# A change to a kernel

A Trainium2 kernel in raw Bass. Each change is traced through the code before it is run; then its result is given, and at the end why.

## The inputs

From the reference program:

~~~python
D_MODEL = 1024
BATCH = 1
SEQ = 1024
DEPTH = 2
DEC_BATCH = 8
DEC_SEQ = 4
PAST_LEN = 256
PAGE_SIZE = 128
N_META = 16
N_A_LAYERS = DEPTH // 2
N_B_LAYERS = DEPTH - N_A_LAYERS
CONV_WIDTH = 3
N_HEADS = 16
HEAD_DIM = D_MODEL // N_HEADS
ATTN_DIM = N_HEADS * HEAD_DIM
D_FF = 4 * D_MODEL
Q_BLOCK = 128
RMS_EPS = 1e-6
FORGET_BIAS = 3.0
NEG_INF = -1e30
kernel_name = "yoco_shortconv_fox_decoder_step"
_drawn_inputs = setup_inputs
def setup_inputs(seed: int = 0) -> dict:
    key = jax.random.key(seed)
    ks = jax.random.split(key, 26)
    f32 = jnp.float32
    n_pages = PAST_LEN // PAGE_SIZE
    n_used = DEC_BATCH * n_pages
    n_pool = (5 * n_used + 3) // 4
    def nrm(k, shape, scale):
        return scale * jax.random.normal(k, shape, f32)
    return {
        "x_prompt": nrm(ks[0], (BATCH, SEQ, D_MODEL), 1.0),
        "x_sample": nrm(ks[1], (DEC_BATCH, DEC_SEQ, D_MODEL), 1.0),
        "cache_k": nrm(ks[2], (n_pool, PAGE_SIZE, N_HEADS, HEAD_DIM), 1.0),
        "cache_v": nrm(ks[3], (n_pool, PAGE_SIZE, N_HEADS, HEAD_DIM), 1.0),
        "cache_logf": jax.nn.log_sigmoid(FORGET_BIAS + nrm(ks[4], (n_pool, PAGE_SIZE, N_HEADS), 1.0)),
        "state_conv": nrm(ks[5], (N_A_LAYERS, DEC_BATCH, CONV_WIDTH - 1, D_MODEL), 1.0),
        "page_table": jax.random.permutation(ks[6], n_pool)[:n_used].reshape(DEC_BATCH, n_pages).astype(jnp.int32),
        "meta_tokens": nrm(ks[7], (N_META, D_MODEL), 1.0),
        "norm_mix": 1.0 + nrm(ks[8], (DEPTH, D_MODEL), 0.02),
        "norm_mlp": 1.0 + nrm(ks[9], (DEPTH, D_MODEL), 0.02),
        "conv_w_in": nrm(ks[10], (N_A_LAYERS, D_MODEL, 3 * D_MODEL), D_MODEL ** -0.5),
        "conv_w": nrm(ks[11], (N_A_LAYERS, CONV_WIDTH, D_MODEL), CONV_WIDTH ** -0.5),
        "conv_w_out": nrm(ks[12], (N_A_LAYERS, D_MODEL, D_MODEL), D_MODEL ** -0.5),
        "norm_kv": 1.0 + nrm(ks[13], (D_MODEL,), 0.02),
        "w_kv": nrm(ks[14], (D_MODEL, 2 * ATTN_DIM), D_MODEL ** -0.5),
        "k_norm": 1.0 + nrm(ks[15], (HEAD_DIM,), 0.02),
        "w_f": nrm(ks[16], (D_MODEL, N_HEADS), 0.5 * D_MODEL ** -0.5),
        "b_f": FORGET_BIAS + nrm(ks[17], (N_HEADS,), 0.1),
        "w_q": nrm(ks[18], (N_B_LAYERS, D_MODEL, ATTN_DIM), D_MODEL ** -0.5),
        "q_norm": 1.0 + nrm(ks[19], (N_B_LAYERS, HEAD_DIM), 0.02),
        "w_o": nrm(ks[20], (N_B_LAYERS, ATTN_DIM, D_MODEL), ATTN_DIM ** -0.5),
        "mlp_w1": nrm(ks[21], (DEPTH, D_MODEL, D_FF), D_MODEL ** -0.5),
        "mlp_w2": nrm(ks[22], (DEPTH, D_FF, D_MODEL), D_FF ** -0.5),
    }
def setup_inputs(seed=0):
    import zlib
    import numpy as np
    out = dict(_drawn_inputs(seed))
    spreads = {}
    factors = {'norm_mlp': 2.736, 'norm_kv': 2.733, 'k_norm': 8.193, 'q_norm': 8.0, 'cache_logf': 16.632}
    for name, (base, spread) in spreads.items():
        noise = np.random.default_rng([zlib.crc32(name.encode()), seed]).standard_normal(out[name].shape)
        drawn = base * np.exp(spread * noise) if base else spread * noise
        out[name] = __import__('jax').numpy.asarray(drawn.astype(out[name].dtype))
    for name, factor in factors.items():
        out[name] = (out[name] * factor).astype(out[name].dtype)
    return out
~~~

## The kernel

This version passes the check below. Parts that the changes do not touch are left out, as marked.

~~~python
from contextlib import ExitStack
import numpy as np
import concourse.bass as bass
from concourse import mybir
F32 = mybir.dt.float32
F32R = mybir.dt.float32r
I32 = mybir.dt.int32
ALU = mybir.AluOpType
ACT = mybir.ActivationFunctionType
P = 128
D = 1024
KC = D // P
# ... lines 13 to 16 left out
NS = DB * DQ
TOK = NPR + NS
G = 3
GW = 358
T = G * GW
# ... lines 22 to 25 left out
NT = 9
# ... lines 27 to 35 left out
U_V = U_K + KC
U_Q = U_V + KC
U_O = U_Q + KC
U_OS = U_O + KC
# ... lines 40 to 66 left out
    for _ in range(NGR - 1):
# ... lines 68 to 116 left out
AX_Q = AX_LF + 1
# ... lines 118 to 125 left out
GROUPS = [
# ... lines 127 to 135 left out
WIDE = [(2, 384), (2, 384), (2, 384), (1, 384), (2, 272), (2, 272), (2, 272), (1, 416)]
PAIRED = {(0, 2): 128, (3, 5): 128, (7, 7): 144}
NG = len(GROUPS)
# ... lines 139 to 149 left out
USE_AT = [(0, 1), (2, 3), (4, 5), (6, 7), (8, 9), (10, 11), (12, 13), (14,)]
USE_AT_FIRST = [(), (0, 1, 2), (3, 4, 5), (6, 7)] + USE_AT[4:]
NORM_HEAD, NORM_BANK, NORM_USE = 1, 5, 13
# ... lines 153 to 158 stand in the diff
SETS = 3
def max_rows(i):
    return (0, TAIL) if i == 0 else (TAIL + P * (i - 1), P)
KEYS = PAST + NS
# ... lines 163 to 165 left out
def trunk(nc, a, out):
    ctx = ExitStack()
    with ctx:
        at = [nc.sbuf_base + (-nc.sbuf_base) % 32]
        def place(name, shape, dt=F32, offset=None):
            size = 4 * int(np.prod(shape[1:]))
            size += -size % 32
            if offset is None:
                offset = at[0]
                at[0] += size
            return nc.alloc_sbuf_tensor_at(name, shape, dt, offset=offset), offset + size
        ACC, _ = place("acc", [P, KC, T])
        hid0 = at[0]
        HH, hid1 = place("hid_hi", [P, KC, T], F32R)
        HL, _ = place("hid_lo", [P, KC, T], F32R)
# ... lines 181 to 195 left out
        QS, _ = place("q_all", [P, KC, T], offset=hid1)
        IN, _ = place("tokens_in", [P, NT, D], offset=hid0)
        raw0 = at[0]
        RAW, wh0 = place("w_raw", [P, 2, KC, P])
        WH, wl0 = place("w_hi", [P, 2, KC, P], F32R)
        WL, _ = place("w_lo", [P, 2, KC, P], F32R)
        IDR, _ = place("ident", [P, P], F32R)
        ident = IDR[:, :].bitcast(F32)
        ones0 = at[0]
        ones, _ = place("ones", [P, P], F32R)
        MASK, _ = place("mask", [P, P], F32R, offset=ones0)
        heads0 = at[0]
        heads1, _ = place("ones_per_head", [P, P], F32R)
        vecs, _ = place("vectors", [P, N_VEC])
        epst, _ = place("eps", [P, 1])
        lf0 = at[0]
        LF, _ = place("gate_logits", [NH, T])
        CST, cst1 = place("conv_states", [P, KC, DB * (CW - 1)], offset=lf0)
        UL, _ = place("conv_last", [P, KC, (DB + 1) * (CW - 1)], offset=cst1)
        VIN, _ = place("vectors_in", [N_VEC, P], offset=lf0 + 1088)
        att0 = at[0]
        XH, _ = place("x_hi", [P, KC, T], F32R)
        XL, _ = place("x_lo", [P, KC, T], F32R)
        R, _ = place("rms_inv", [P, T])
        t10 = at[0]
        T1, t1e = place("t1", [P, T])
        t20 = at[0]
        T2, _ = place("t2", [P, T + 16])
        T1R, _ = place("t1_r", [P, T], F32R, offset=t10)
        T2R, _ = place("t2_r", [P, T], F32R, offset=t20)
        kw0 = at[0]
        KW, kwe = place("k_work", [P, 2, T])
        TSQ, o = place("token_squares", [P, NT], offset=kw0 + 4 * T + 24)
        TRI, _ = place("token_rms_inv", [P, NT], offset=o)
        ot0 = at[0]
        OT, _ = place("out_tiles", [P, NT, P])
        att1 = at[0]
        SQ = {}
        for half, offset in ((U_K, hid1), (U_Q, ot0)):
# ... lines 235 to 238 left out
        STI, _ = place("states_in", [DB * (CW - 1), D], offset=kw0)
        CO, _ = place("conv_out", [(DB + 1) * (CW - 1), D], offset=kw0)
        YO, _ = place("y_out", [P, NT, D], offset=att0)
        WFR, o = place("wf_raw", [P, KC, NH], offset=kwe)
        WFX, o = place("wf_hi_lo", [P, KC, 3 * NH], F32R, offset=o)
        BF, _ = place("b_f", [NH, 1], offset=att1)
        PTAB, o = place("page_ids", [1, DB * NPAGE], I32, offset=att1 + 32)
        NMR, o = place("row_max", [P, 2, NT], F32R, offset=o)
        TRI2, _ = place("token_rms_inv2", [P, NT], offset=o)
# ... lines 248 to 274 left out
        HS, HS_R = zip(*[both(f"h_op{i}", [P, 4, HALF], x) for i, x in enumerate(H_AT)])
# ... lines 276 to 281 left out
        W_HI0, _ = place("w_op_first_hi", [P, 4, 512], F32R, offset=H_AT[7])
# ... lines 283 to 299 left out
        LFX, _ = place("gate_logits_lo", [NH, T], offset=hid1 + slot * 2)
        LT, _ = place("logf_tiles", [P, NT, NH], offset=hid1 + slot * 5)
        MASKF, _ = place("mask_f32", [P, P], offset=hid1 + slot * 5 + 1024)
# ... lines 303 to 308 left out
        C8, _ = place("minus_8_sums", [NH, NPR], offset=hid1 + slot * 6)
        CH8, _ = place("sums_8_hi", [NH, NPR], F32R, offset=hid1 + slot * 4)
        CL8, _ = place("sums_8_lo", [NH, NPR], F32R, offset=hid1 + slot * 7 - 128)
# ... lines 312 to 323 left out
        VH = put("v_hi", [P, 2, NT, P], F32R)
        VL = put("v_lo", [P, 2, NT, P], F32R)
        PF = put("probs_f32", [P, 2, 768])
        PBH = put("probs_hi", [P, HI_RING, 768], F32R)
        PBL = put("probs_lo", [P, HI_RING, 768], F32R)
# ... lines 329 to 336 left out
        VRAW = put("v_raw", [P, NT, P])
# ... lines 338 to 347 left out
        VN, _ = place("v_new", [3 * NS, D], offset=decode_end[0])
# ... lines 349 to 372 left out
        MW, _ = place("mask_wide", [HQ, NH, DQ], offset=heads0 + 128)
# ... lines 374 to 381 left out
        def banks(x):
            return x.rearrange("p (g w) -> p g w", g=G)
# ... lines 384 to 389 left out
        unit_done, unit_read = sem("unit_done"), sem("unit_read")
        aux_done, aux_read = sem("aux_done"), sem("aux_read")
        const_ready, zero_ready, heads_zero = sem("const_ready"), sem("zero_ready"), sem("heads_zero")
        x_free = sem("x_free")
# ... lines 394 to 426 left out
        m_init, v_zero, vo_ones, inv_done, o_fin = sem("m_init"), sem("v_zero"), sem("vo_ones"), sem("inv_done"), sem("o_fin")
# ... lines 428 to 440 left out
        def ge(eng, s, value):
            if not isinstance(value, (int, np.integer)) or value > 0:
                eng.wait_ge(s, value)
        wait_value = {}
        def ge_apart(eng, s, value):
            if not isinstance(value, (int, np.integer)):
                if eng not in wait_value:
                    wait_value[eng] = eng.alloc_register("wait_value")
                eng.reg_add(wait_value[eng], value, 0)
                eng.wait_ge(const_ready, 1)
                eng.wait_ge(s, wait_value[eng])
            else:
                ge(eng, s, value)
# ... lines 454 to 467 left out
        def round_unit(c, i=0, stride=2):
# ... lines 469 to 472 left out
            ge(act, unit_done, u - 1)
            act.activation(WH[:, s], RAW[:, s], ACT.Copy).then_inc(w_hi, 1)
        def cut_unit(c, i=0, stride=2):
            if isinstance(i, int) and c + stride * i >= N_UNITS:
                return
            u, s = c + stride * i, c % 2
# ... lines 479 to 498 stand in the diff
        def result(c):
            return PS[:, G * (c % 2):G * (c % 2) + G, 0:GW]
        def residual_hi(split, m):
            act.activation(XH[:, m], ACC[:, m], ACT.Copy,
                           scale=vecs[:, bass.ds(SPLITS[split] + m, 1)]).then_inc(x_hi, 1)
        def residual_lo(split, m):
            dve.wait_ge(x_hi, 8 * SPLIT_AT[split] + m + 1)
            dve.scalar_tensor_tensor(XL[:, m], ACC[:, m], vecs[:, bass.ds(SPLITS[split] + m, 1)],
                                     XH[:, m].bitcast(F32), ALU.mult, ALU.subtract).then_inc(x_lo, 1)
# ... lines 508 to 510 left out
        def first_lo(part, m):
            a, b = FIRST_PARTS[part]
            dve.wait_ge(x_hi, KC * part + m + 1)
            dve.scalar_tensor_tensor(XL[:, m, a:b], ACC[:, m, a:b], vecs[:, m:m + 1], XH[:, m, a:b].bitcast(F32),
                                     ALU.mult, ALU.subtract).then_inc(x_lo, 1)
# ... lines 516 to 521 left out
        def column_sums(first, weights, wait, hi=None, groups=range(G)):
# ... lines 523 to 542 left out
        def rms_column_root(s):
            n = AX_ST[s]
            act.wait_ge(aux_done, n + 1)
            sums = PS[:, 6 + n % 2, 0:2 * NT].rearrange("p (t x) -> p t x", x=2)[:, :, 0]
            act.activation(TRI2[:, 0:NT - 1], sums[:, 0:NT - 1], ACT.Sqrt, scale=1.0 / D, bias=epst[:, 0:1])\
               .then_inc(t_root, 1)
            act.activation(TRI2[0:LAST, NT - 1:NT], sums[0:LAST, NT - 1:NT], ACT.Sqrt, scale=1.0 / D,
# ... lines 550 to 564 left out
        def rms_rows(first):
            for g in range(G):
                n, w = first + g, min(512, TOK - 512 * g)
                act.wait_ge(aux_done, n + 1)
                act.activation(R[:, 512 * g:512 * g + w], PS[:, 6 + n % 2, 0:w], ACT.Copy).then_inc(aux_read, 1)
        def x_ready(split):
            return lambda k: pe.wait_ge(x_lo, 8 * SPLIT_AT[split] + k + 1)
        def turn_tokens(par, n, groups):
            for g in groups:
                pe_bank = 6 + (n[0] + g) % 2
                ge_apart(pe, aux_read, n[1] + g - 1)
                for t in range(4 * g, min(4 * g + 4, NT)):
                    tok, rows = sides(t)
                    mm = pe.transpose(PS[0:rows, pe_bank, P * (t % 4):P * (t % 4) + P],
                                      KW[:, par, tok:tok + rows], ident[:, :])
# ... lines 580 to 607 left out
        def load_a(w, Q, b, i):
            for j, to in enumerate((("a11", "a12"), ("a21", "a22"))[i]):
# ... lines 610 to 640 left out
        def product(Q, n, l=0, first=False):
# ... lines 642 to 650 left out
            else:
                pe.wait_ge(unit_read, U_F[l] + (2 if n else 1))
# ... lines 653 to 833 left out
        def relu_scaled(B, q):
            h = QUARTERS[q][1]
            dve.wait_ge(m_read, NREAD * B + (1, 4, 6, 7)[q])
            dve.scalar_tensor_tensor(UB[USLOT[q]], UB[USLOT[q]], 0.0, half(R, h), ALU.max, ALU.mult).then_inc(u_fin, 1)
        READS = (("c11", 3, 2), ("u2", 4, 3), ("u3", 5, 0), ("c22", 5, 1), ("u4", 5, 1), ("c21", 6, 2), ("c12", 7, 3))
        NREAD = len(READS)
        def u_sum(B, x):
            name, product_no, p = READS[x - 1]
            dve.wait_ge(m_done, NPROD * B + product_no)
            if x < 3:
# ... lines 844 to 846 left out
                other = U2
            else:
                dve.wait_ge(m_read, NREAD * B + x - (1 if x < 6 else 2))
                other = U2 if x in (3, 5, 7) else U3
# ... lines 851 to 859 left out
            dve.tensor_tensor(two(to), pair(p), two(other), ALU.add).then_inc(m_read, 1)
        def ax(first, stride, i):
            return (first, first + stride * i)
        def halves(hh):
            return slice(HD * hh, HD * hh + HD), slice(HD - HD * hh, P - HD * hh)
# ... lines 865 to 878 left out
        def max_logits(h, u):
# ... lines 880 to 894 left out
            elif x == "M":
                for j, i in enumerate(FIRST_KEYS):
# ... lines 897 to 956 left out
        def logits(t):
# ... lines 958 to 967 left out
            for c, j, q0, w, keys, bank, col in GROUPS[g]:
                diagonal, paired = q0 == P * j, (g, j) in PAIRED or (g, j + 1) in PAIRED
                b, k = 2 * (t % 2) + bank, slice(P * j, P * j + keys)
                mm = pe.matmul(PS[0:keys, b, col:col + w], ck[:, k], qa[:, q0:q0 + w], start=(g, j) not in PAIRED,
                               stop=False)
                mm = pe.matmul(PS[0:keys, b, col:col + w], DK[hh][:, k], QB[hh][:, q0:q0 + w], start=False,
# ... lines 974 to 977 left out
                elif diagonal and not paired:
                    mm = pe.matmul(PS[0:keys, b, col:col + keys], MASK[:, 0:keys], IDR[:, 0:keys], start=False,
                                   stop=True)
            mm.then_inc(st_done, 1)
        def wide(x, t):
            nb, w = WIDE[t % NG]
            return x[:, 0:nb * w].rearrange("p (b w) -> p b w", b=nb)
        def wide_logits(t):
            nb, w = WIDE[t % NG]
            return PS[:, 2 * (t % 2):2 * (t % 2) + nb, 0:w]
        def exp_logits(t):
            h, g = divmod(t, NG)
            act.wait_ge(st_done, t + 1)
            ge(act, l_done, ops_done(t - 2))
            act.activation(wide(PF[:, t % 2], t), wide_logits(t), ACT.Exp, scale=SCALE).then_inc(e_done, 1)
            if g == NG - 1:
                act.activation(PF8[0:TAIL, h % 2], PS[0:TAIL, 2 * (t % 2) + 1, 0:TAIL], ACT.Exp, scale=SCALE)\
                   .then_inc(e_done, 1)
            ge(act, pv_done, t - 2)
            act.activation(wide(PBH[:, t % HI_RING], t), wide_logits(t), ACT.Exp, scale=SCALE).then_inc(h_done, 1)
            if g == NG - 1:
                act.activation(P8H[0:TAIL, h % 2], PS[0:TAIL, 2 * (t % 2) + 1, 0:TAIL], ACT.Exp, scale=SCALE)\
                   .then_inc(h_done, 1)
        def probs_lo(t):
            h, g = divmod(t, NG)
            dve.wait_ge(e_done, ops_done(t))
# ... lines 1004 to 1010 stand in the diff
                                  ALU.subtract).then_inc(l_done, 1)
        def v_raw(m):
            return VRAW if m else OT
        def values_hi(h):
            m, hh = head(h)
            own, _ = halves(hh)
            act.wait_ge(v_loaded, 32 * (m + 1))
            ge(act, pv_done, NG * (h - 1))
            act.activation(VH[:, hh, :, own], v_raw(m)[:, :, own], ACT.Copy).then_inc(v_hi, 1)
        def values_lo(h):
            m, hh = head(h)
            own, _ = halves(hh)
            dve.wait_ge(v_hi, h + 1)
            dve.tensor_tensor(VL[:, hh, :, own], v_raw(m)[:, :, own], VH[:, hh, :, own].bitcast(F32), ALU.subtract)\
               .then_inc(v_lo, 1)
        def weigh_values(t, uses=()):
            h, g = divmod(t, NG)
            _, hh = head(h)
            if g == 0:
                pe.wait_ge(v_lo, h + 1)
            if g == 0 or CHUNK_OF[g] != CHUNK_OF[g - 1]:
                ge(pe, acc_free, 3 * h + CHUNK_OF[g] - 1)
# ... lines 1033 to 1039 stand in the diff
                pe.matmul(to, VH[:, hh, j], ph, start=(j == 0), stop=False)
                pe.matmul(to, VL[:, hh, j], ph, start=False, stop=False)
                mm = pe.matmul(to, VH[:, hh, j], pl, start=False, stop=last)
                done = j == GROUPS[g][-1][1]
# ... lines 1044 to 1063 left out
        def divide(h):
            m, hh = head(h)
            own, _ = halves(hh)
            dve.wait_ge(inv_loaded[hh], 16 * (m + 1))
            dve.tensor_tensor(QS[own, m, 0:NPR], OS[own, hh], INV[own, :], ALU.mult).then_inc(o_fin, 1)
# ... lines 1069 to 1104 left out
        def d_queries_lo(b):
# ... lines 1106 to 1109 left out
            dve.scalar_tensor_tensor(CSL[:, :], CS[:, b], -1.0 / SCALE, CSH[:, :].bitcast(F32),
                                     ALU.mult, ALU.subtract).then_inc(qc_lo, 1)
# ... lines 1112 to 1148 left out
        def d_norm(b):
# ... lines 1150 to 1153 left out
            dve.tensor_scalar(SD[:, KEYS:KEYS + NS], SD[:, PAST:KEYS], DST[:, 2, c:c + 1], None, ALU.mult).then_inc(dn_done, 1)
            dve.tensor_scalar(SD[:, KEYS + NS:KEYS + 2 * NS], SD[:, PAST:KEYS], DST[:, 2, c:c + 1], None, ALU.mult)\
               .then_inc(dn_done, 1)
            dve.wait_ge(dn_done, 4 * b + 3)
            dve.tensor_scalar(SD[:, 0:KEYS], SD[:, 0:KEYS], DST[:, 2, c:c + 1], None, ALU.mult).then_inc(dn_done, 1)
        def ps_probs():
            return PS[:, D_ROWS, KEYS:KEYS + (NPAGE + 1) * HQ]
        def d_turn_probs(b):
            ge(pe, dp_used, 2 * b)
            pe.wait_ge(dn_done, 4 * b + 4)
            for g in range(NPAGE + 1):
                keys = min(P, KEYS + 2 * NS - P * g)
# ... lines 1166 to 1251 left out
        def staged_free(eng, n):
            if n == 2 * KC - 1:
                eng.wait_ge(st_kept[0], 32 * KC)
            elif n < 2 * KC - 2:
                ge(eng, st_kept[n % 2], 32 * (n // 2))
        def attention_loaders(stage_out):
# ... lines 1258 to 1284 left out
            def load_inverse(h):
                m, hh = head(h)
                own, _ = halves(hh)
# ... lines 1288 to 1292 left out
            def attention_loads():
                for c in range(2):
                    load_unit(a["w_o"][0], 0, P * c, U_O + c)
# ... lines 1296 to 1298 left out
                sp.wait_ge(v_zero, 1)
# ... lines 1300 to 1303 left out
                sp.wait_ge(unit_done, U_O)
                sp.wait_ge(v_zero, 2)
# ... lines 1306 to 1325 left out
            def load_o(n):
                load_unit(a["w_o"][0], 0, P * (n % KC), U_O + n)
# ... lines 1328 to 1378 left out
            pool.wait_ge(ext_ready, 4 * n + 4)
        def wide_mask(n):
            pool.memset(WIDE_MASK[n][:, :], 0.0).then_inc(p_const, 1)
# ... lines 1382 to 1387 stand in the diff
            extend(0)
            pool.memset(MASKF[:, :], 0.0).then_inc(p_const, 1)
            pool.wait_ge(p_const, 1)
# ... lines 1391 to 1393 left out
            pool.wait_ge(c_stored, 32)
            wide_mask(0)
            pool.wait_ge(st_kept[0], 32 * (KC - 1))
# ... lines 1397 to 1407 stand in the diff
            extend(2)
            pool.wait_ge(v_lo, HEADS)
            pool.wait_ge(st_done, NG * (HEADS - 1))
# ... lines 1411 to 1422 left out
                               pattern=[[-DQ, NH], [0, DQ]], channel_multiplier=1).then_inc(d_const, 1)
            pool.wait_ge(d_mask, DB + 1)
            for b in range(DB):
# ... lines 1426 to 1436 stand in the diff
                if g == 1 and NORM_HEAD < h <= NORM_HEAD + G:
                    root(AX_Q + 3 * (KC - 1) + h - NORM_HEAD - 1, NORM_BANK, h - NORM_HEAD - 1)
                h, g = divmod(t - 1, NG)
# ... lines 1440 to 1453 left out
                if t == NG + 3:
                    act.wait_ge(v_lo, 2)
                    square(U_Q, KC - 1, 0)
                if t == NG + 4:
                    square(U_Q, KC - 1, 1)
# ... lines 1459 to 1461 left out
                if t == 3 * NG + 3:
                    round_unit(U_O + 1)
# ... lines 1464 to 1468 left out
                if g == 2 and h < HEADS - 1:
                    values_hi(h + 1)
# ... lines 1471 to 1502 left out
            for n in range(1, DB):
# ... lines 1504 to 1506 left out
                if n <= 3:
                    round_unit(U_O + n + 1)
# ... lines 1509 to 1514 left out
                if 3 < n < DB - 1:
                    round_unit(U_O + n + 1)
# ... lines 1517 to 1523 left out
            round_unit(U_O + DB)
# ... lines 1525 to 1528 left out
            round_unit(U_O + DB + 1)
# ... lines 1530 to 1536 left out
            act.activation(EX[:, :], EXF[:, :], ACT.Copy).then_inc(ex_ready, 1)
        def past_copy(g):
            act.wait_ge(past_done, g + 1)
            act.activation(CS[:, 2 * g:2 * g + 2, 0:PAST],
# ... lines 1541 to 1549 stand in the diff
                    probs_lo(t + 1)
                if h + 1 < HEADS:
                    for u in uses_at(h)[g]:
                        reduce_max(h + 1, u)
                        if h > 1 and u == 0:
                            divide(h - 2)
                    if t == 4:
                        dve.wait_ge(vo_ones, 4)
                    if g == 4:
                        values_lo(h + 1)
# ... lines 1560 to 1563 left out
                if t == NG + 5:
                    head_lo(U_Q, 2 * KC - 1, 1)
                if t == 2 * NG + 5:
                    stage_lo(2 * KC - 2, QS[:, KC - 2, 0:NPR])
                if t == 3 * NG + 5:
                    cut_unit(U_O + 1)
# ... lines 1570 to 1610 left out
            for n in range(1, DB):
# ... lines 1612 to 1618 left out
                else:
                    if n <= 3:
                        add_prompt(n - 1)
                        cut_unit(U_O + n + 1)
                    if n > 5:
                        add_prompt(n - 2)
                        cut_unit(U_O + n)
# ... lines 1626 to 1629 left out
                if n == 1:
                    cut_unit(U_O + 2)
                d_values_lo(n)
                if n == 4:
                    add_prompt(3)
                    cut_unit(U_O + 5)
# ... lines 1636 to 1645 left out
            cut_unit(U_O + DB)
# ... lines 1647 to 1651 left out
            cut_unit(U_O + DB + 1)
        def tail_ones():
            for hh in range(2):
                _, other = halves(hh)
                dve.memset(VH[:, hh, NT - 1, other].bitcast(F32), 0.0).then_inc(v_zero, 1)
            dve.memset(P8H[:, :, :].bitcast(F32), 0.0).then_inc(v_zero, 1)
            dve.memset(P8L[:, :, :].bitcast(F32), 0.0).then_inc(v_zero, 1)
            dve.wait_ge(v_zero, 6)
            for hh in range(2):
                _, other = halves(hh)
                dve.memset(VH[0:LASTP, hh, NT - 1, other].bitcast(F32), 1.0).then_inc(v_zero, 1)
# ... lines 1663 to 1669 left out
        def past_scan(b):
            dve.wait_ge(past_kept, 6)
            dve.tensor_tensor_scan(CS[:, b], heads1[0:NH, 0:1].bitcast(F32).to_broadcast([NH, KEYS]), CS[:, b],
                                   0.0, ALU.mult, ALU.add).then_inc(d_sums, 1)
        def add_prompt(n):
            dve.wait_ge(unit_done, U_O + n + 1)
            s = n % 2
            dve.tensor_tensor(banks(ACC[:, n])[:, 0:2], PS[:, 2 * s:2 * s + 2, 0:GW], banks(ACC[:, n])[:, 0:2], ALU.add)\
               .then_inc(unit_read, 1)
        def first_max(n, k=0):
            if k == 0:
                pe.wait_ge(p_round, 1)
                pe.wait_ge(m_init, 2)
                pe.wait_ge(aux_read, AX_Q + 3 * n)
            max_logits(0, FIRST_USES[n][k])
        def late_norm(g):
# ... lines 1686 to 1689 left out
            pe.matmul(PS[:, NORM_BANK, 0:GW], heads1[:, :], SQ[U_Q][1][1][:, c], start=True, stop=False)
# ... lines 1691 to 1693 left out
        def uses_of(h, g):
            at = [[] for _ in GROUPS[g]]
            if h + 1 < HEADS:
                for k, u in enumerate(u for u in uses_at(h)[g] if u != USE_AHEAD.get(g + 1) and u != USE_AHEAD.get(g)):
                    at[min(2 * k if h > 0 and g == 0 else k, len(at) - 1)].append((h + 1, u))
            if g == NG - 1 and NORM_HEAD <= h < NORM_HEAD + G:
                at[1].append(h - NORM_HEAD)
            if g == 0 and h > 0:
                at[0].insert(0, (h, NUSE - 1))
            return at
# ... lines 1704 to 1706 left out
        def first_logits():
            pe.wait_ge(unit_read, U_O - 1)
            logits(0)
        def attention_tensor():
# ... lines 1711 to 1717 stand in the diff
                if h == HEADS - 1 and g == 2:
                    past_turn(0)
                    past_turn(1)
                if h == HEADS - 1 and g == 4:
# ... lines 1722 to 1727 stand in the diff
                use_ahead(h, g)
                weigh_values(t, uses_of(h, g))
            for u in range(KC):
                unit(U_O + u, hi=HH, lo=HL, ready=o_ready if u == 0 else None,
                     mid={k: decode_step(KC * u + k) for k in range(KC)}, groups=(0, 1), bank=lambda s, g: 2 * s + g)
        def decode_step(at):
            def f():
                n, p = divmod(at, SLOT)
                if n < DB and p in TURN_AT[n]:
                    d_turn_keys(n, TURN_AT[n][p])
                if p == (2 if n < DB else 3) and 1 <= n <= DB:
                    d_turn_probs(n - 1)
                if p == 4 and 1 <= n <= DB:
                    d_weigh(n - 1, 0)
                    d_weigh(n - 1, 1)
                    if n < DB:
                        d_turn_keys(n, 3)
                if p == 6 and 1 <= n <= DB:
                    d_turn_out(n - 1)
                if p == 6 and n < DB:
                    d_logits(n)
# ... lines 1749 to 1783 left out
        def y_scalar():
            for j, (kind, c, t) in enumerate(Y_TASKS):
# ... lines 1786 to 1796 left out
        def store_y():
            y, ys = out["y_prompt"][0], out["y_sample"].rearrange("b t d -> (b t) d")
            stores = 0
            for j, (kind, c, t) in enumerate(Y_TASKS):
# ... lines 1801 to 1973 left out
        def _(scalar):
# ... lines 1975 to 2044 left out
            def f_hidden(l, k):
                act.wait_ge(unit_read, U_F[l] + k + 1)
# ... lines 2047 to 2075 left out
            def mlp(l):
                s, Q0 = F_NORM[l], NQ * l
                rms_split_hi(s)
                act.wait_ge(unit_done, U_F[l])
# ... lines 2080 to 2091 left out
                act.wait_ge(unit_done, U_F[l] + 1)
# ... lines 2093 to 2096 left out
                act.wait_ge(unit_done, U_F[l] + 2)
# ... lines 2098 to 2120 left out
            for m in range(KC):
                round_unit(U_OUT + m + 2)
                act.wait_ge(unit_read, U_OUT + m + 1)
# ... lines 2124 to 2139 left out
            for m in range(1, KC):
                ge(act, x_ssq, 8 + m - 1)
                act.activation(KW[:, m % 2], ACC[:, m], ACT.Square).then_inc(x_sq, 1)
# ... lines 2143 to 2146 left out
            def head_square(u0, n, part):
                z = n if u0 == U_K else KC + n
                if part == 0:
                    act.wait_ge(unit_read, u0 + n + 1)
                    ge(act, z_fin, z - 1)
                    act.activation(SQ[u0][n % 2][0][:, :], KW[:, n % 2], ACT.Square).then_inc(z_sq, 1)
                else:
                    ge(act, z_fin, z)
                    act.activation(T2R[:, :], KW[:, n % 2], ACT.Square).then_inc(z_hi, 1)
# ... lines 2156 to 2178 left out
            def copy_k(n):
                stage_hi(n, KW[:, n % 2, 0:NPR])
                act.activation(KSS[:, n], KW[:, n % 2, NPR:TOK], ACT.Copy).then_inc(ks_kept, 1)
# ... lines 2182 to 2212 left out
            for m in range(KC):
                if m == 3:
                    keep_v(i, 0)
                if m < KC - 1:
                    act.wait_ge(x_free, m + 1)
                else:
                    act.wait_ge(unit_done, U_Q)
# ... lines 2220 to 2253 left out
            for m in range(KC):
                if m < KC - 1:
                    round_unit(U_OS + m + 2)
                act.wait_ge(unit_read, U_OS + m + 1)
# ... lines 2258 to 2264 left out
        def _(vector):
# ... lines 2266 to 2272 left out
            dve.memset(R[:, TOK:T], 1.0).then_inc(t_ssq, 1)
# ... lines 2274 to 2298 left out
            def scaled(c, i, stride, to, by):
                u = c + stride * i
                dve.wait_ge(unit_done, u + 1)
                dve.tensor_tensor(banks(to), result(c), banks(by), ALU.mult).then_inc(unit_read, 1)
# ... lines 2303 to 2307 left out
            def mixer(i, first=False):
                for m2 in range(2):
# ... lines 2310 to 2315 left out
                    dve.wait_ge(unit_read, c + 6 * i + 1)
                    cut_unit(c + 3, i, 6)
                    scaled(c + 1, i, 6, T1[:, :], T1[:, :])
                    dve.wait_ge(unit_read, c + 1 + 6 * i + 1)
                    dve.tensor_tensor(UP[:, CW - 1:CW - 1 + NPR], T1P, RP, ALU.mult).then_inc(u_ready, 1)
                    dve.tensor_tensor(US[:, :, CW - 1:], T1S, RS, ALU.mult).then_inc(u_ready, 1)
# ... lines 2322 to 2328 left out
                    for j in range(CW):
# ... lines 2330 to 2333 left out
                        for to, x in src:
                            if j == 0:
                                dve.tensor_scalar(to, x, tap, None, ALU.mult).then_inc(conv_step, 1)
# ... lines 2337 to 2342 left out
                    dve.wait_ge(unit_read, c + 2 + 6 * i + 1)
                    dve.tensor_tensor(T1[:, :], T1[:, :], R[:, :], ALU.mult).then_inc(h_raw, 1)
# ... lines 2345 to 2348 left out
            def add_residual(c, i, m):
                u = c + 2 * i
                dve.wait_ge(unit_done, u + 1)
                dve.tensor_tensor(banks(ACC[:, m]), result(c), banks(ACC[:, m]), ALU.add).then_inc(unit_read, 1)
            def add_squares(f, m):
                dve.wait_ge(x_sq, (KC - 1) * f + m)
                dve.wait_ge(x_ssq, KC * f + m)
                dve.tensor_tensor(T2[:, 0:T], T2[:, 0:T], KW[:, m % 2], ALU.add).then_inc(x_ssq, 1)
# ... lines 2357 to 2386 left out
            def f_relu(l, k):
                dve.wait_ge(unit_done, U_F[l] + k + 1)
# ... lines 2389 to 2393 left out
                dve.scalar_tensor_tensor(banks(T1[:, :]), result(U_F[l] + k), 0.0, banks(R[:, :]), ALU.max, ALU.mult)\
                   .then_inc(unit_read, 1)
# ... lines 2396 to 2430 left out
            def mlp(l, with_last=None):
                s, Q0 = F_NORM[l], NQ * l
                rms_split_lo(s)
                dve.wait_ge(unit_done, U_F[l])
                dve.wait_ge(unit_read, U_F[l])
                if l:
                    dve.memset(R[:, TOK:T], 1.0).then_inc(t_ssq, 1)
# ... lines 2438 to 2450 left out
                dve.wait_ge(unit_done, U_F[l] + 1)
# ... lines 2452 to 2544 left out
            dve.memset(R[:, TOK:T], 1.0).then_inc(t_ssq, 1)
# ... lines 2546 to 2559 left out
            def head_fin(n, par, gain, to):
                dve.wait_ge(z_inv, n + 1)
                dve.scalar_tensor_tensor(to, KW[:, par], vecs[:, gain:gain + 1], T2[:, 0:T],
                                         ALU.mult, ALU.mult).then_inc(z_fin, 1)
# ... lines 2564 to 2572 left out
            for n in range(KC):
# ... lines 2574 to 2581 left out
                scaled(U_K + n, 0, 2, KW[:, n % 2], R[:, :])
                if n:
                    head_fin(n - 1, 1 - n % 2, G_KN, KW[:, 1 - n % 2])
                head_lo(U_K, n, n % 2)
                if n:
                    stage_lo(n - 1, KW[:, 1 - n % 2, 0:NPR])
                    cut_unit(U_K + n + 2)
            head_fin(KC - 1, 1, G_KN, KW[:, 1])
            cut_unit(U_V + 2)
            keys_kept(KC - 2)
            scaled(U_V, 0, 2, KW[:, 0], R[:, :])
            stage_lo(KC - 1, KW[:, 1, 0:NPR])
            cut_unit(U_V + 3)
            keys_kept(KC - 1)
            scaled(U_V + 1, 0, 2, KW[:, 1], R[:, :])
# ... lines 2597 to 2601 left out
            dve.tensor_tensor(Z[:, :], LF[:, :], R[0:NH, :], ALU.mult).then_inc(gate_step, 1)
# ... lines 2603 to 2605 left out
            dve.scalar_tensor_tensor(ZN[:, :], Z[:, :], -1.0, Z[:, :], ALU.mult, ALU.min).then_inc(gate_step, 1)
# ... lines 2607 to 2615 left out
            with dve.Fori(1, KC // 2 - 1) as i:
                for c in range(2):
                    cut_unit(U_V + c + 2, i)
                    dve.wait_ge(aux_read, AX_V + 3 * (c - 2) + 6 * i + G)
                    scaled(U_V + c, i, 2, KW[:, c], R[:, :])
            i = KC // 2 - 1
            dve.wait_ge(gate_step, 7)
            dve.tensor_tensor_scan(C8[:, :], heads1[0:NH, 0:1].bitcast(F32).to_broadcast([NH, NPR]), LF[:, 0:NPR],
                                   0.0, ALU.mult, ALU.add).then_inc(gate_step, 1)
            dve.wait_ge(gate_step, 8)
            dve.tensor_scalar(C8[:, :], C8[:, :], -1.0 / SCALE, None, ALU.mult).then_inc(gate_step, 1)
# ... lines 2627 to 2632 left out
            scaled(U_V, i, 2, KW[:, 0], R[:, :])
            for m in range(KC):
                if m < KC - 1:
                    dve.wait_ge(x_free, m + 1)
                else:
                    dve.wait_ge(unit_done, U_Q)
                residual_lo(3, m)
            dve.wait_ge(aux_read, AX_V + 3 * (KC - 3) + G)
            scaled(U_V + 1, i, 2, KW[:, 1], R[:, :])
            cut_unit(U_V + 3, i)
            dve.memset(NMR[:, :, :].bitcast(F32), 0.0).then_inc(m_init, 1)
            dve.memset(NMX[:, :, :], MASKED).then_inc(m_init, 1)
            dve.wait_ge(m_init, 2)
            for n in range(KC):
                if n == 0:
                    cut_unit(U_Q + 2)
                    dve.wait_ge(aux_read, AX_V + 3 * KC)
# ... lines 2650 to 2664 stand in the diff
                    head_lo(U_Q, KC + n, n % 2)
                if n == KC - 2:
                    dve.memset(OT[:, NT - 1], 0.0).then_inc(v_zero, 1)
                if 0 < n < KC - 1:
                    for u in FIRST_USES[n][0:2]:
                        reduce_max(0, u)
                    stage_lo(KC + n - 1, QS[:, n - 1, 0:NPR])
# ... lines 2672 to 2677 stand in the diff
                dve.tensor_tensor(ACC[:, m, 2 * GW:T], PS[:, G * (m % 2), 0:GW], ACC[:, m, 2 * GW:T], ALU.add)\
                   .then_inc(unit_read, 1)
                if m > 1:
# ... lines 2681 to 2689 left out
        def _(tensor):
# ... lines 2691 to 2724 left out
            unit(0, ready=part_ready(0), groups=(0,), ends=False, mid={2: turn_at(5), 5: turn_at(6)})
            unit(1, groups=(0,), ends=False, mid={1: turn_at(7), 3: turn_at(8)})
            unit(0, ready=part_ready(1), groups=(1, 2))
            unit(1, groups=(1, 2), mid={2: turn_first_rms})
            for c in range(2, 6):
                unit(c, 0, 6)
            def mixer(i):
                for c in range(6):
                    unit(c, i, 6)
            with pe.Fori(1, KC // 2) as i:
                mixer(i)
            def eight(u0, turn=0, hi=XH, lo=XL, ready=None, after=None, short=False, **part):
                unit(u0, turn, 2, hi, lo, ready, **part)
                if after:
                    after()
                unit(u0 + 1, turn, 2, hi, lo, **part)
                with pe.Fori(1, KC // 2 - short) as i:
                    unit(u0, turn + i, 2, hi, lo, **part)
                    unit(u0 + 1, turn + i, 2, hi, lo, **part)
                if short:
                    unit(u0, turn + KC // 2 - 1, 2, hi, lo)
# ... lines 2746 to 2756 left out
            def mlp(l, then=None):
# ... lines 2758 to 2761 left out
                unit(U_F[l], ready=x_ready(F_SPLIT[l]))
                rms_columns(s)
                unit(U_F[l] + 1, mid={4: turn})
# ... lines 2765 to 2776 left out
                def f(groups):
                    return lambda: column_sums(n, heads1, lambda: pe.wait_ge(z_lo, z + 1), SQ[u0][c][1], groups)
                return {6: f((0, 1)), 7: f((2,))}
            def turn_k(i, c):
                def f(groups):
                    def g():
                        if 0 in groups:
                            pe.wait_ge(z_fin, c + 2 * i + 1)
                        turn_tokens(c % 2, ax(AX_K + G + 6 * c, 12, i), groups)
                    return g
                return {4: f((0, 1)), 5: f((2,))}
            def turn_v(i, c, at=4):
                def f(groups):
                    def g():
                        if 0 in groups:
                            pe.wait_ge(unit_read, U_V + c + 2 * i + 1)
                        turn_tokens(c % 2, ax(AX_V + 3 * c, 6, i), groups)
                    return g
                return {at: f((0, 1)), at + 1: f((2,))}
            pe.wait_ge(down_read, NDOWN - 2)
            unit(U_K, ready=x_ready(2))
# ... lines 2798 to 2817 left out
            unit(U_K + 1, mid={1: key_norm_columns, 4: key_norm_rows})
            unit(U_K, 1, mid={1: sums_of(0)[6], 2: sums_of(0)[7], 5: turn_k(0, 0)[4], 6: turn_k(0, 0)[5], 7: sums_of(1)[6]})
            unit(U_K + 1, 1, mid={0: sums_of(1)[7], **turn_k(0, 1), **sums_of(2)})
            with pe.Fori(2, KC // 2) as i:
                unit(U_K, i, mid={**turn_k(i - 1, 0), **head_sums(U_K, 1, ax(AX_K - 6, 12, i), 2 * i - 1)})
                unit(U_K + 1, i, mid={**turn_k(i - 1, 1), **head_sums(U_K, 0, ax(AX_K, 12, i), 2 * i)})
            last = KC // 2 - 1
            unit(U_V, mid={**turn_k(last, 0), **head_sums(U_K, 1, ax(AX_K + 6 * (KC - 1), 0, 0), KC - 1)})
            unit(U_V + 1, mid=turn_k(last, 1))
            unit(U_V, 1, mid={**turn_v(0, 0, 1), **turn_v(0, 1, 6)})
            unit(U_V + 1, 1, mid=turn_v(1, 0))
            with pe.Fori(2, KC // 2 - 1) as i:
                unit(U_V, i, mid=turn_v(i - 1, 1))
                unit(U_V + 1, i, mid=turn_v(i, 0))
            unit(U_V, KC // 2 - 1, mid=turn_v(KC // 2 - 2, 1))
            unit(U_V + 1, KC // 2 - 1, mid=turn_v(KC // 2 - 1, 0), tile_done=x_free)
# ... lines 2834 to 2841 left out
            unit(U_Q, ready=x_ready(3), mid={**turn_v(last, 1, 5), 7: turn_logf})
            unit(U_Q + 1, mid=head_sums(U_Q, 0, ax(AX_Q, 0, 0), KC))
            for n in range(1, KC - 1):
                sums, mid = head_sums(U_Q, n % 2, ax(AX_Q + 3 * n, 0, 0), KC + n), {}
                for k in range(len(FIRST_USES[n])):
                    def first(n=n, k=k):
                        first_max(n, k)
                    mid[2 + k] = first
                def norm(n=n, f=sums[6]):
                    if FIRST_USES[n]:
# ... lines 2852 to 2862 stand in the diff
            for j in Y_TAIL:
                turn_y(j)
_OUTS = (("y_prompt", (1, SEQ, D)), ("y_sample", (DB, DQ, D)), ("k_prompt", (1, NPR, NH, HD)),
         ("v_prompt", (1, NPR, NH, HD)), ("logf_prompt", (1, NPR, NH)), ("conv_prompt", (1, 1, CW - 1, D)),
# ... lines 2867 to 2882 left out
~~~

## The check

Each version is built for the chip and then run in the instruction-level simulator with its race detector on. The run must end, and the outputs must be finite and agree with the reference within bounds. A version can fail by a data race, a semaphore race, a deadlock, NaN or inf, wrong values, a read of memory that it has not written, or a refusal by the build. The simulator fills memory that was never written with NaN and refuses most reads of bytes that still belong to an earlier tile.

## Change 1, to the kernel above

~~~diff
--- before.py
+++ after.py
@@ -153,6 +153,8 @@
 USE_AHEAD = {4: 7, 5: 9}
 SHIFT_AT = {5: "AB"}
 FIRST_USES = [(), (), (), (0, 1, 2, 3), (4, 5, 6, 7), (8, 9, 10, 11), (12, 13, 14), (15,)]
+LAST_K = [4, 5, 6, 2, 3, 0, 1, 7]
+PROBS_FREE, LOW_FREE, HIGH_FREE = 3, 5, 7
 RING = 2
 SHORT = 272
 HI_RING = 3
@@ -479,20 +481,20 @@
             dve.wait_ge(w_hi, u + 1)
             dve.tensor_tensor(WL[:, s], RAW[:, s], WH[:, s].bitcast(F32), ALU.subtract).then_inc(w_lo, 1)
         def unit(c, i=0, stride=2, hi=XH, lo=XL, ready=None, mid=None, groups=range(G), bank=lambda s, g: G * s + g,
-                 tile_done=None, ends=True):
+                 tile_done=None, ends=True, order=range(KC)):
             u, s = c + stride * i, c % 2
             pe.wait_ge(w_lo, u + 1)
             ge(pe, unit_read, u - 1)
-            for k in range(KC):
-                if mid and k in mid:
-                    mid[k]()
+            for at, k in enumerate(order):
+                if mid and at in mid:
+                    mid[at]()
                 if ready:
                     ready(k)
                 for n, (w, x) in enumerate(((WH, hi), (WH, lo), (WL, hi))):
                     for g in groups:
                         mm = pe.matmul(PS[:, bank(s, g), 0:GW], w[:, s, k], x[:, k, g * GW:(g + 1) * GW],
-                                       start=(k == 0 and n == 0), stop=(k == KC - 1 and n == 2))
-                if tile_done and k < KC - 1:
+                                       start=(at == 0 and n == 0), stop=(at == KC - 1 and n == 2))
+                if tile_done and at < KC - 1:
                     mm.then_inc(tile_done, 1)
             if ends:
                 mm.then_inc(unit_done, 1)
@@ -1004,7 +1006,7 @@
             dve.wait_ge(h_done, ops_done(t))
             ge(dve, pv_done, t - 2)
             nb, w = WIDE[g]
-            dve.tensor_tensor(PBL[:, t % HI_RING, 0:nb * w], PF[:, t % 2, 0:nb * w],
+            dve.tensor_tensor(PBL[:, (t + 1) % HI_RING, 0:nb * w], PF[:, t % 2, 0:nb * w],
                               PBH[:, t % HI_RING, 0:nb * w].bitcast(F32), ALU.subtract).then_inc(l_done, 1)
             if g == NG - 1:
                 dve.tensor_tensor(P8L[0:TAIL, h % 2], PF8[0:TAIL, h % 2], P8H[0:TAIL, h % 2].bitcast(F32),
@@ -1033,7 +1035,7 @@
             pe.wait_ge(l_done, ops_done(t))
             for c, j, q0, n, keys, bank, col in GROUPS[g]:
                 a, x = q0 - CHUNKS[c][0], WIDE[g][1] * bank + col
-                ph, pl = (PBH[:, t % HI_RING, x:x + n], PBL[:, t % HI_RING, x:x + n]) if keys == P else \
+                ph, pl = (PBH[:, t % HI_RING, x:x + n], PBL[:, (t + 1) % HI_RING, x:x + n]) if keys == P else \
                     (P8H[:, h % 2], P8L[:, h % 2])
                 to = PS[:, 6 + (3 * h + c) % 2, a:a + n]
                 last = g == CHUNK_END[c] and j == GROUPS[g][-1][1]
@@ -1382,6 +1384,10 @@
             pool.wait_ge(p_const, 3 + n)
             pool.affine_select(out=WIDE_MASK[n][:, :], in_=WIDE_MASK[n][:, :], compare_op=ALU.is_ge, fill=MASKED,
                                base=512 - P, pattern=[[-1, 512]], channel_multiplier=1).then_inc(p_wide, 1)
+        def other_half(eng, hh):
+            _, other = halves(hh)
+            eng.memset(VL[:, hh, :, other].bitcast(F32), 0.0).then_inc(vo_ones, 1)
+            eng.memset(VH[:, hh, 0:NT - 1, other].bitcast(F32), 1.0).then_inc(vo_ones, 1)
         def attention_pool():
             pool.wait_ge(unit_done, U_K)
             pool.wait_ge(x_ssq, 16)
@@ -1397,11 +1403,9 @@
             pool.wait_ge(st_kept[1], 32 * (KC - 1))
             extend(1)
             pool.wait_ge(unit_done, U_O)
-            for hh in range(2):
-                _, other = halves(hh)
-                pool.memset(VL[:, hh, :, other].bitcast(F32), 0.0).then_inc(vo_ones, 1)
-                pool.memset(VH[:, hh, 0:NT - 1, other].bitcast(F32), 1.0).then_inc(vo_ones, 1)
-                pool.wait_ge(vo_ones, 2 * hh + 2)
+            pool.wait_ge(vo_ones, 2)
+            other_half(pool, 1)
+            pool.wait_ge(vo_ones, 4)
             pool.wait_ge(unit_read, U_O)
             wide_mask(1)
             pool.wait_ge(p_wide, 2)
@@ -1426,11 +1430,12 @@
                 ge(pool, ds_used, b)
                 pool.tensor_copy(MBC[:, PAST:KEYS], MB[:, b]).then_inc(mb_ready, 1)
         def attention_scalar(square, root, inverse, stage_hi):
-            act.wait_ge(unit_done, U_O)
+            act.wait_ge(x_free, KC - 1 + PROBS_FREE)
+            exp_logits(0)
+            act.wait_ge(x_free, KC - 1 + HIGH_FREE)
+            values_hi(0)
             keep_shift(0, "C")
-            exp_logits(0)
             exp_logits(1)
-            values_hi(0)
             for t in range(2, NG * HEADS):
                 exp_logits(t)
                 h, g = divmod(t, NG)
@@ -1541,9 +1546,6 @@
                            PS[0:NH, 4 + g % 2, :].rearrange("h (b k) -> h b k", b=2), ACT.Copy)\
                .then_inc(past_kept, 1)
         def attention_vector(head_lo, head_fin, stage_lo):
-            probs_lo(0)
-            dve.wait_ge(vo_ones, 2)
-            values_lo(0)
             for t in range(NG * HEADS):
                 h, g = divmod(t, NG)
                 if t + 1 < NG * HEADS:
@@ -1711,7 +1713,6 @@
             first_max(KC - 1)
             pe.wait_ge(m_init, 3)
             logits(1)
-            pe.wait_ge(unit_read, U_O)
             pe.wait_ge(nm_kept, N_SH)
             for t in range(NG * HEADS):
                 h, g = divmod(t, NG)
@@ -1722,6 +1723,8 @@
                     past_turn(2)
                 if h == HEADS - 1 and g == 7:
                     past_turn(3)
+                if t == 1:
+                    pe.wait_ge(unit_read, U_O)
                 if t == 5:
                     pe.wait_ge(v_zero, 8)
                 logits(t + 2)
@@ -2650,15 +2653,8 @@
                 if n == 2:
                     dve.wait_ge(logf_stored, 48)
                     dve.wait_ge(c_stored, 32)
-                if n == KC - 1:
-                    dve.wait_ge(unit_done, U_O)
-                    dve.memset(VRAW[:, NT - 1], 0.0).then_inc(v_zero, 1)
                 if n < KC - 1:
                     scaled(U_Q + n, 0, 2, KW[:, n % 2], R[:, :])
-                else:
-                    to, x, by = banks(KW[:, n % 2]), result(U_Q + n), banks(R[:, :])
-                    dve.tensor_tensor(to[:, 0:1], x[:, 0:1], by[:, 0:1], ALU.mult).then_inc(m_init, 1)
-                    dve.tensor_tensor(to[:, 1:G], x[:, 1:G], by[:, 1:G], ALU.mult).then_inc(unit_read, 1)
                 if 0 < n < KC - 1:
                     head_fin(KC + n - 1, 1 - n % 2, G_QN, QS[:, n - 1])
                 if n < KC - 1:
@@ -2672,6 +2668,16 @@
                     for u in FIRST_USES[n][2:]:
                         reduce_max(0, u)
                     cut_unit(U_Q + n + 2)
+            dve.wait_ge(x_free, KC - 1 + HIGH_FREE)
+            other_half(dve, 0)
+            probs_lo(0)
+            dve.wait_ge(unit_done, U_O)
+            to, x, by = banks(KW[:, (KC - 1) % 2]), result(U_O - 1), banks(R[:, :])
+            dve.tensor_tensor(to[:, 0:1], x[:, 0:1], by[:, 0:1], ALU.mult).then_inc(m_init, 1)
+            dve.wait_ge(vo_ones, 2)
+            values_lo(0)
+            dve.tensor_tensor(to[:, 1:G], x[:, 1:G], by[:, 1:G], ALU.mult).then_inc(unit_read, 1)
+            dve.memset(VRAW[:, NT - 1], 0.0).then_inc(v_zero, 1)
             attention_vector(head_lo, head_fin, stage_lo)
             for m in range(KC):
                 dve.wait_ge(unit_done, U_OS + m + 1)
@@ -2852,11 +2858,10 @@
                         pe.wait_ge(red_done, reds_through(0, FIRST_USES[n][-1]))
                         pe.wait_ge(nm_kept, sum(USES[u] in SHIFTS for u in range(FIRST_USES[n][-1] + 1)))
                     f()
-                def end(n=n, f=sums[7]):
-                    f()
-                    if n == KC - 2:
-                        first_logits()
-                unit(U_Q + n + 1, mid={**mid, 6: norm, 7: end})
+                if n < KC - 2:
+                    unit(U_Q + n + 1, mid={**mid, 6: norm, 7: sums[7]})
+                else:
+                    unit(U_Q + n + 1, mid={**mid, 5: first_logits, 6: norm, 7: sums[7]}, order=LAST_K, tile_done=x_free)
             attention_tensor()
             eight(U_OS, 0, HH, HL, sample_ready, groups=(2,), bank=lambda s, g: G * s)
             mlp(1, turn_y_with)
~~~

### Trace

1. Hunks in order.
   - Constants `LAST_K`, `PROBS_FREE, LOW_FREE, HIGH_FREE = 3, 5, 7` are added.
   - `unit` gains `order`; `mid`, start/stop flags and `tile_done` go by position `at`.
   - `probs_lo` and `weigh_values` move `PBL` to slot `(t + 1) % HI_RING`.
   - `other_half` is split out. Pool keeps half 1 and waits `vo_ones` 2; DVE takes half 0.
   - `attention_scalar` replaces `unit_done, U_O` with `x_free` 10 and 14, and puts `exp_logits(0)` and `values_hi(0)` before `keep_shift(0, "C")`.
   - `attention_vector` loses its preamble.
   - PE's `unit_read, U_O` wait moves from before the loop to t == 1.
   - DVE's n == 7 work moves after the loop, in a new order.
   - The last Q unit gets `first_logits` at position 5, `order=LAST_K` and `tile_done=x_free`.

2. `unit` with the default order. `at` equals `k`, so other units are unchanged. For `LAST_K`, the start flag falls on tile 4 with n == 0, the stop on tile 7 with n == 2. Each bank sees one start and all eight tiles once. `WH[:, s, k]` and `x[:, k]` share `k`, so only the summation order changes.

3. The count of `x_free`. The last `U_V` unit gives 7 increments and the last `U_Q` unit 7 more. Value 10 means tiles 4, 5, 6 are read; 14 means all but 7. Could a later matmul raise the count early? PE is the only visible incrementer, and the Trainium skill's TensorE page says matmuls start and complete in program order. The older waits `x_free, m + 1` stop at 7, before the second batch.

4. Which bytes are written before `unit_done` reaches U_O? T = 1074, so one tile is 4296 bytes; `XH` spans 0 to 34368 from `att0`, `XL` 34368 to 68736. The base of `put` is left out. The printed sizes give, if `v_hi` starts at `att0`: VH 0–9216, VL 9216–18432, PF 18432–24576, PBH 24576–33792, PBL 33792–43008.
   - PF[0], 18432–21504, lies in XH tiles 4 and 5; PBH[0], 24576–27648, in tiles 5 and 6. Both are free at 10.
   - VL lies in tiles 2 to 4, VH in 0 to 2. All are free at 14.
   - PBL[0] would be 33792–36864, touching XH tile 7 (30072–34368), still live. PBL[1] is 36864–39936, in XL tiles 0 and 1, free at 14.
   
   The order 4,5,6 / 2,3 / 0,1 / 7 and the slot shift fit that base exactly. `LOW_FREE` has no visible reader; DVE waits for the stronger `HIGH_FREE`.

5. The shifted ring. t = 0, 1, 2, 3 write PBL 1, 2, 0, 1, and `weigh_values` reads the same slot. Reuse at t = 3 follows `ge(dve, pv_done, t - 2)`, which is 1, so group 0 has been consumed. At t = 127 the slot is 128 % 3 = 2 on both sides.

6. `first_logits` at position 5 of the last unit. The unit, odd, holds banks 3, 4, 5 (with U_Q even); `logits(0)` writes banks 0 and 1. Those belonged to U_Q + 6. `pe.wait_ge(unit_read, U_O - 1)` requires that unit to be read, and DVE's `scaled(U_Q + 6, ...)` precedes its n == 6 reductions, so no cycle forms. Start flags in banks 0 and 1 clear nothing in 3 to 5. Positions 2, 3, 4 hold the maxima of (12, 13, 14), so key 5 is free.

7. Does `logits(0)` now miss an ordering from `norm`? It precedes the n == 6 waits on `red_done` and `nm_kept`, but follows the n == 5 waits covering uses 0 to 11. `SHIFT_AT = {5: "AB"}` and `USE_AT` suggest shifts A and B at or before use 11. In later heads, use 15 is issued in `weigh_values` at g == 0, after groups 0 and 1 have had their logits, so those groups cannot need it. The waits at the head of `logits` are left out; the printed schedule shows no missing input.

8. ACT order and possible deadlock. `exp_logits(0)` needs `st_done` 1, from position 5. `values_hi(0)` needs `x_free` 14, reached after position 6. PE's position 6 waits on reductions through use 14, which DVE issues inside n == 6 before its new `x_free` wait, and on earlier shifts. `keep_shift(0, "C")` comes later, but use 15 is issued after the unit and PE waits `nm_kept, N_SH` only after `logits(1)`. `exp_logits(1)` stays after the shift. PF[1] and PBH[1] are written after `st_done` 2, and `logits(1)` follows `m_init` 3, which follows `unit_done, U_O`.

9. DVE sequence. After 14: two memsets raise `vo_ones` to 2; `probs_lo(0)` waits only on ACT; after `unit_done, U_O` bank 3 is read and `m_init` becomes 3; then `values_lo(0)` waits `v_hi` 1; then banks 4 and 5 are read and `unit_read` becomes U_O; then VRAW is cleared. Does anything ACT needs for `v_hi` wait on `unit_read` U_O? The visible V load follows `sp.wait_ge(v_zero, 1)`, from the n == 6 memset. Its exact lines are left out, but SP's `unit_done, U_O` and `v_zero, 2` waits come after it. PE waits on that `unit_read` only at t == 1, after `weigh_values(0)`, whose `v_lo` 1 is already ahead of it on DVE.

10. The moved PE wait. Between its old and new places PE issues `logits(2)` into banks 0, 1 and `weigh_values(0)` into bank 6. `USE_AT_FIRST[0]` is empty and `USE_AHEAD` has no 0, so no maximum can enter banks 4 or 5 at t == 0. `logits(1)` uses banks 2 and 3, freed by U_Q + 6 and `m_init` 3. At t == 1 the wait stands ahead of uses 0, 1, 2.

11. `vo_ones` with two producers. Pool increments only after `pool.wait_ge(vo_ones, 2)`, so DVE's wait for 2 can only be met by its own memsets, and 4 needs Pool's pair. PE reads VH[0] and VL[0] after `v_lo` 1, which follows the wait for 2. Head 1 follows `dve.wait_ge(vo_ones, 4)` at t == 4. ACT writes only the `own` columns, disjoint from `other`. VH's row block NT − 1 stays with `tail_ones`.

12. VRAW's memset keeps `unit_done, U_O` ahead of it and remains `v_zero`'s second increment, so SP's wait for 2 still means the same. `KW[:, 1]` is written later than before, never earlier, and `result(U_O - 1)` is the same odd half.

13. Weighing. The riskiest new access is DVE writing PBL slot 1 and VH/VL while tile 7 is still read; `dve.wait_ge(x_free, KC - 1 + HIGH_FREE)` with the slot shift closes it on the computed layout. The next risk is `logits(0)` ahead of `norm`, supported by the n == 5 waits. Remaining doubt lies in left-out lines. The forecast is a pass.

Verdict before the run: it passes the check (chance of passing: 77 in 100).

### Result

The version passed the check. It also gave the right result on a Trainium2 chip.

## Why change 1 passed

A near version failed with a semaphore race:

~~~text
SemaphoreRace: Pool (I-1902) increments semaphore 213:vo_ones from 2 to 3 and is not ordered after DVE (I-6604)'s wait for it >= 2, which can be met by DVE (I-6596) (incremented it to 1), DVE (I-6597) (incremented it to 2) and also by DVE (I-6596) (incremented it to 1) and this update: on hardware the wait may pass after either.
~~~

From that version to this one:

~~~diff
--- before.py
+++ after.py
@@ -1404,4 +1404,5 @@
             extend(1)
             pool.wait_ge(unit_done, U_O)
+            pool.wait_ge(vo_ones, 2)
             other_half(pool, 1)
             pool.wait_ge(vo_ones, 4)
~~~

The easiest place to break was `vo_ones`. The change gives it two producers: DVE runs `other_half(dve, 0)`, Pool runs `other_half(pool, 1)`, and DVE then executes `dve.wait_ge(vo_ones, 2)` ahead of `values_lo(0)`. The line that keeps it right is Pool's `pool.wait_ge(vo_ones, 2)`: Pool's pair can only raise the count from 2 to 4, so DVE's wait for 2 is met by DVE's own two memsets alone.

The near version differs by exactly that line. Its message says Pool (I-1902) takes `213:vo_ones` from 2 to 3 unordered with DVE (I-6604)'s wait. That wait could then be met by I-6596 plus Pool's update instead of I-6596 and I-6597. By the code, I-6597 is likely the VH memset. The rule, taken from the message, is that a wait must not be satisfiable by different sets of increments.

The other new risk is early writes over `XH` and `XL`. `act.wait_ge(x_free, KC - 1 + PROBS_FREE)`, the waits for `KC - 1 + HIGH_FREE` and the `PBL` slot `(t + 1) % HI_RING` keep them off tiles not yet read (the slot shift keeps the first `PBL` write off tile 7), on a layout whose base is left out. Those waits count tiles in order because, as the Trainium skill's TensorE page states, matmuls complete in program order.

The trace in hindsight. The forecast was right. Step 11 decided it: it names the Pool wait for 2 and shows that DVE's wait can be met only by DVE's memsets, which the near version's message confirms. The recount agrees: tiles of 4296 bytes, PBL[0] at 33792–36864 against XH tile 7 at 30072–34368, `x_free` at 10 and 14, slots 1, 2, 0, 1. Step 13 ranked the PBL write first and did not list `vo_ones` among the main risks, though step 11 had closed it. Step 4 assumed that `v_hi` starts at `att0`; step 7 inferred the shifts from constants, and step 9 could not see the V load's lines. The pass settles those doubts for the checker, and the chip run gave the right result.

To carry over. When a semaphore's increments are split between two engines and a third point waits on an intermediate value, check that the second producer's first increment is ordered after the increments that this wait counts, or after the wait itself. When buffers are reused early by tile count, compute the byte overlap of each new write with the tiles still unread.
